# A change to a kernel

A Trainium2 kernel in Tile. Each change is traced through the code before it is run; then its result is given, and at the end why.

## The inputs

From the reference program:

~~~python
D_MODEL = 1024
BATCH = 1
SEQ = 1024
DEPTH = 1
ML_H = 4
ML_HD = D_MODEL // 8
ML_W = ML_H * ML_HD
ML_CONV = 4
ML_CHUNK = 64
ATT_H = 8
ATT_KV = 2
ATT_HD = 64
ATT_W = ATT_H * ATT_HD
WINDOW = 128
ATT_BLOCK = WINDOW
ROPE_THETA = 10000.0
MIX_W = ML_W + ATT_W
IN_COLS = 4 * ML_W + 2 * ML_H + ATT_W + 2 * ATT_KV * ATT_HD
D_FF = 2816
FFN_CONV = 3
N_MOD = 6
RMS_EPS = 1e-6
HEAD_DIM = 64
N_Q_HEADS = 8
N_KV_HEADS = 2
Q_PER_KV = N_Q_HEADS // N_KV_HEADS
ATTN_WIDTH = N_Q_HEADS * HEAD_DIM
KV_WIDTH = N_KV_HEADS * HEAD_DIM
ROPE_PAIRS = HEAD_DIM // 4
Q_BLOCK = 128
POOL_WINDOWS = (2, 4, 8, 16)
N_POOL_GROUPS = len(POOL_WINDOWS)
POOL_WIDTH = D_MODEL - ATTN_WIDTH
POOL_GROUP_DIM = POOL_WIDTH // N_POOL_GROUPS
MIX_WIDTH = ATTN_WIDTH + POOL_WIDTH
IN_WIDTH = ATTN_WIDTH + 2 * KV_WIDTH + POOL_WIDTH
D_FF_2 = ((8 * D_MODEL // 3 + 255) // 256) * 256
GRID_W = 64
EPS = 1e-6
_drawn_inputs = setup_inputs
def setup_inputs(seed=0):
    out = dict(first_inputs(seed))
    for name, value in second_inputs(seed + 1).items():
        if name != "x":
            out[name + "_2"] = value
    return out
def setup_inputs(seed=0):
    import zlib
    import numpy as np
    out = dict(_drawn_inputs(seed))
    spreads = {}
    factors = {'pre_mix_g': 3.751,
     'ml_conv_b': 8.0,
     'ml_i_b': 200.0,
     'ml_norm_g': 7.46,
     'attn_sinks': 8.0,
     'attn_norm_g': 4.042,
     'post_mix_g': 3.787,
     'pre_ffn_g': 2.773,
     'ffn_conv_b': 6.994,
     'post_ffn_g': 3.962,
     'norm1_g_2': 2.774,
     'q_norm_g_2': 8.0,
     'k_norm_g_2': 8.0,
     'pool_b_2': 6.442,
     'pool_scale_2': 3.127,
     'norm2_g_2': 7.709}
    for name, (base, spread) in spreads.items():
        noise = np.random.default_rng([zlib.crc32(name.encode()), seed]).standard_normal(out[name].shape)
        drawn = base * np.exp(spread * noise) if base else spread * noise
        out[name] = __import__('jax').numpy.asarray(drawn.astype(out[name].dtype))
    for name, factor in factors.items():
        out[name] = (out[name] * factor).astype(out[name].dtype)
    return out
~~~

## The kernel

This version passes the check below. Parts that the changes do not touch are left out, as marked.

~~~python
import math
from contextlib import ExitStack
import numpy as np
import concourse.bass as bass
import concourse.tile as tile
from concourse import mybir
F32 = mybir.dt.float32
F32R = mybir.dt.float32r
AF = mybir.ActivationFunctionType
ALU = mybir.AluOpType
AX = mybir.AxisListType
P = 128
D = 1024
S = 1024
NT = S // P
KD = D // P
FF = 2816
NP = FF // P
SLOT = 1056
NU, NW, NR = 17, 11, 3
EPS = 1e-6
NEG = -1e30
PRM = {"mlw": (0, 32), "mlb": (32, 8), "ffw": (40, 132), "ffb": (172, 44), "ang": (216, 4), "plb": (220, 4), "pls": (224, 4), "c": (228, 8), "gb": (236, 2)}
NPRM = 238
CST = {}
# ... lines 26 to 29 left out
NCST = _o
WINDOWS = (2, 4, 8, 16)
class Net:
    def __init__(self, tc, io):
        self.tc, self.nc, self.io = tc, tc.nc, io
        self.ctx = ExitStack()
        e = self.ctx.enter_context
        self.cp = e(tc.tile_pool(name="cp", bufs=1))
        self.hp = e(tc.tile_pool(name="hp", bufs=4))
        self.up = e(tc.tile_pool(name="up", bufs=NU))
        self.sp = e(tc.tile_pool(name="sp", bufs=4))
        self.ps = None
        self.dp = e(tc.tile_pool(name="dp", bufs=1, space=bass.MemoryType.DRAM))
        self.n_hi = 0
        self.uid = 0
    def nm(self, s):
        self.uid += 1
        return f"{s}_{self.uid}"
    def U(self, dt=F32, name="u"):
        return self.up.tile([P, SLOT], dt, tag="U", name=self.nm(name))
    def W(self, dt=F32, name="w"):
        return self.up.tile([P, SLOT], dt, tag="W", name=self.nm(name), bufs=NW)
    def R(self, name="r"):
        return self.up.tile([P, SLOT], F32, tag="R", name=self.nm(name), bufs=NR)
    def H(self, dt=F32R):
        return self.hp.tile([P, KD, 512], dt, tag="H", name=self.nm("h"))
    def Dps(self):
        return self.ps.tile([P, 1024], F32, tag="D", name=self.nm("d"), bufs=self.banks[0])
    def Mps(self):
        return self.ps.tile([P, 512], F32, tag="M", name=self.nm("m"), bufs=self.banks[1])
    def Fps(self):
        return self.ps.tile([P, 512], F32, tag="F", name=self.nm("f"), bufs=self.banks[2])
    def Sps(self):
        return self.ps.tile([P, 512], F32, tag="S", name=self.nm("s"), bufs=self.banks[3])
    def psum(self, d, m, f, s=0):
        if self.ps is not None:
            self.ps_ctx.close()
        self.ps_ctx = ExitStack()
        self.banks = (d, m, f, s)
        self.ps = self.ps_ctx.enter_context(self.tc.tile_pool(name=self.nm("ps"), bufs=1, space=bass.MemoryType.PSUM, reuse_waits="tile"))
    def small(self, n, name="s"):
        return self.sp.tile([P, n], F32, tag=f"s{n}", name=self.nm(name), bufs=12 if n <= 4 else 4)
    def split(self, hi, lo, src, eng=None):
        nc = self.nc
        if eng is None:
            eng = "act" if self.n_hi % 2 else "pool"
            self.n_hi += 1
        if eng == "act":
            nc.scalar.activation(hi, src, AF.Copy)
        elif eng == "dve":
            nc.vector.tensor_copy(hi, src)
        else:
            nc.gpsimd.tensor_scalar(hi, src, 1.0, 0.0, op0=ALU.mult, op1=ALU.add)
        nc.vector.tensor_tensor(lo, src, hi.bitcast(F32), op=ALU.subtract)
    def mm3(self, out, a, b, start, stop):
        nc = self.nc
        nc.tensor.matmul(out, a[0], b[0], start=start, stop=False)
        nc.tensor.matmul(out, a[0], b[1], start=False, stop=False)
        nc.tensor.matmul(out, a[1], b[0], start=False, stop=stop)
    def weights(self, items):
        self.w_items, self.w_raw, self.w_split, self.w_at = items, [], [], 0
    def w_load(self, upto):
        while len(self.w_raw) < min(upto, len(self.w_items)):
            ap = self.w_items[len(self.w_raw)]
            t = self.R("raw")
            self.nc.sync.dma_start(out=t[:, 0:ap.shape[1]], in_=ap)
            self.w_raw.append(t[:, 0:ap.shape[1]])
    def w_prep(self, upto):
        self.w_load(upto)
        while len(self.w_split) < min(upto, len(self.w_items)) and len(self.w_split) not in self.w_H:
            raw = self.w_raw[len(self.w_split)]
            n = raw.shape[1]
            hi, lo = self.W(F32R, "hi"), self.W(F32R, "lo")
            self.split(hi[:, 0:n], lo[:, 0:n], raw)
            self.w_split.append((hi[:, 0:n], lo[:, 0:n]))
    def w_next(self, ahead, raw_ahead=2):
        i = self.w_at
        self.w_at += 1
        self.w_prep(i + 1 + ahead)
        self.w_load(i + 1 + ahead + raw_ahead)
        return self.w_split[i]
    def rstd(self, ss, n, scale=1.0 / D, eps=EPS):
        r = self.small(n, "rstd")
        self.nc.gpsimd.tensor_scalar(r, ss, scale, eps, op0=ALU.mult, op1=ALU.add)
        self.nc.gpsimd.tensor_tensor(r, r, self.neghalf[:, 0:n], op=ALU.pow)
        return r
    def sumsq(self, src):
        ss = self.small(1, "ss")
        self.nc.scalar.activation(self.junk, src, AF.Square, accum_out=ss)
        return ss
    def to_hT(self, h, hT, n):
        nc = self.nc
        half, o = n // 4, (n % 4) * P
        hi, lo = hT[0][half], hT[1][half]
        for b in range(2):
            pt = self.Mps()
            for k in range(4):
                nc.tensor.transpose(pt[:, k * P:(k + 1) * P], h[:, (4 * b + k) * P:(4 * b + k + 1) * P], self.ident)
            ptv = pt.rearrange("p (k t) -> p k t", k=4)
            a, c = hi[:, 4 * b:4 * b + 4, o:o + P], lo[:, 4 * b:4 * b + 4, o:o + P]
            nc.scalar.activation(a, ptv, AF.Copy)
            nc.vector.tensor_tensor(c, ptv, a.bitcast(F32), op=ALU.subtract)
    def new_hT(self):
        hT = ([None, None], [None, None])
        return hT
    def hT_alloc(self, hT, half):
        hT[0][half] = self.H()
        hT[1][half] = self.H()
    def st(self, hT, n, k):
        o = (n % 4) * P
        return hT[0][n // 4][:, k, o:o + P], hT[1][n // 4][:, k, o:o + P]
    def mv(self, hT, half, k):
        return hT[0][half][:, k, :], hT[1][half][:, k, :]
    def form_a(self, hT, w):
        d = self.Dps()
        for half in range(2):
            for k in range(KD):
                ws = tuple(x[:, k * P:(k + 1) * P] for x in w)
                self.mm3(d[:, half * 512:(half + 1) * 512], ws, self.mv(hT, half, k), k == 0, k == KD - 1)
        return d
    def form_b(self, out, hT, n, w, per):
        N = out.shape[1]
        for k in range(KD):
            t, j = w[k // per], k % per
            self.mm3(out, self.st(hT, n, k), tuple(x[:, j * N:(j + 1) * N] for x in t), k == 0, k == KD - 1)
    def bvec(self, ap, n=1024, slot=None):
        t = (slot or self.U)(name="bv")
        self.nc.sync.dma_start(out=t[:, 0:n], in_=ap.partition_broadcast(P))
        return t[:, 0:n]
    def mod_acc(self, j):
        nc = self.nc
        acc = self.U(name="acc")[:, 0:1024]
        nc.gpsimd.memset(acc, 0.0)
        nc.sync.dma_start(out=acc[0:1], in_=self.io["b_ada"][j * D:(j + 1) * D].unsqueeze(0))
        return acc
    def mod_k(self, acc, j, k, slot):
        w = slot(name="ada")[:, 0:1024]
        self.nc.sync.dma_start(out=w, in_=self.io["w_ada"][k * P:(k + 1) * P, j * D:(j + 1) * D])
        self.nc.vector.scalar_tensor_tensor(acc, w, self.cact[:, k:k + 1], acc, op0=ALU.mult, op1=ALU.add)
# ... lines 169 to 171 left out
        ps = self.Dps()
        hs = [slice(0, 512), slice(512, 1024)]
# ... lines 174 to 208 left out
    def step(self, gen, n=1):
        for _ in range(n):
            next(gen, None)
    def mod_row(self, j, slot=None):
        return self.bvec(self.modr[j, :], slot=slot)
    def weights_in_H(self):
        hi, lo = self.H(), self.H()
        out = []
        for i in range(4):
            self.w_load(self.w_at + 3)
            raw = self.w_raw[self.w_at]
            self.w_split.append(None)
            self.w_at += 1
            a, b = (x[:, 2 * i:2 * i + 2, :].rearrange("p a b -> p (a b)") for x in (hi, lo))
            self.split(a, b, raw)
            out.append((a, b))
        return out
    def run(self):
        nc, tc, io = self.nc, self.tc, self.io
        cst = self.cp.tile([P, NCST], F32, name="cst")
        prm = self.cp.tile([P, NPRM], F32, name="prm")
# ... lines 230 to 232 left out
        C = lambda n: cst[:, CST[n][0]:CST[n][0] + CST[n][1]]
        R = lambda n: prm[:, PRM[n][0]:PRM[n][0] + PRM[n][1]]
        self.C, self.prm_of = C, R
        self.ident, self.ones = C("ident"), C("ones")
        self.neghalf = self.cp.tile([P, 16], F32, name="neghalf")
        nc.gpsimd.memset(self.neghalf, -0.5)
        self.junk = self.cp.tile([P, 1024], mybir.dt.bfloat16, name="junk")
        self.modr = self.dp.tile([6, D], F32, name="modr")
        self.vmd = self.dp.tile([NT, P, 512], F32, name="vmd")
        self.ogd = self.dp.tile([NT, P, 512], F32, name="ogd")
        self.oad = self.dp.tile([NT, P, 512], F32, name="oad")
        self.x1d = self.dp.tile([S, D], F32, name="x1d")
        self.x2d = self.dp.tile([S, D], F32, name="x2d")
        self.x3d = self.dp.tile([S, D], F32, name="x3d")
# ... lines 247 to 268 left out
        h4T, x3 = self.mixer2(h3T)
# ... lines 270 to 272 left out
    def start(self):
        nc, io = self.nc, self.io
        c = self.prm_of("c")
        self.cact = self.cp.tile([P, 8], F32, name="cact")
# ... lines 277 to 280 left out
        def load_x(n):
            x = self.U(name="x")
            nc.sync.dma_start(out=x[:, 0:1024], in_=io["x"][n * P:(n + 1) * P, :])
            xs.append(x[:, 0:1024])
            rs.append(self.rstd(self.sumsq(xs[n]), 1))
# ... lines 286 to 295 left out
        def norm(n):
            if n % 4 == 0:
                self.hT_alloc(hT, n // 4)
            nc.vector.scalar_tensor_tensor(xs[n], xs[n], rs[n], Gs, op0=ALU.mult, op1=ALU.mult)
            if n:
                nc.gpsimd.tensor_tensor(xs[n], xs[n], sh, op=ALU.add)
            else:
                nc.vector.tensor_tensor(xs[n], xs[n], shp, op=ALU.add)
                nc.scalar.activation(sh, shp, AF.Copy)
            self.to_hT(xs[n], hT, n)
# ... lines 306 to 320 left out
    def mixer1(self, hT):
        nc, io, C, R = self.nc, self.io, self.C, self.prm_of
# ... lines 323 to 326 left out
        sinkb = self.cp.tile([P, 8], F32, name="sinkb")
        nc.sync.dma_start(out=sinkb, in_=io["attn_sinks"].partition_broadcast(P))
        nsink = self.cp.tile([P, 8], F32, name="nsink")
        nc.vector.tensor_scalar(nsink, sinkb, -1.0, None, op0=ALU.mult)
        mkr = self.cp.tile([P, 640], F32R, name="mkr")
# ... lines 332 to 336 left out
        def rope1(a, b, src, n):
            G = src.shape[1]
            s4 = src.rearrange("p g (e d) -> p g e d", e=2)
            a4 = a.rearrange("p g (e d) -> p g e d", e=2)
            b4 = b.rearrange("p g (e d) -> p g e d", e=2)
            nc.vector.tensor_tensor(a4, s4, cos1[:, n, :].unsqueeze(1).unsqueeze(1).broadcast_to([P, G, 2, 32]), op=ALU.mult)
            nc.vector.tensor_tensor(b4[:, :, 0, :], s4[:, :, 1, :], nsin1[:, n, :].unsqueeze(1).broadcast_to([P, G, 32]), op=ALU.mult)
            nc.vector.tensor_tensor(b4[:, :, 1, :], s4[:, :, 0, :], sin1[:, n, :].unsqueeze(1).broadcast_to([P, G, 32]), op=ALU.mult)
            nc.gpsimd.tensor_tensor(a, a, b, op=ALU.add)
        wkv = [self.w_next(1) for _ in range(2)]
        kT = [self.U(F32R, "kT")[:, 0:1024] for _ in range(4)]
# ... lines 348 to 363 left out
        rat = self.cp.tile([P, 8], F32, name="rat")
        oT = {}
        def q_proj(n):
            qp = self.Fps()
            self.form_b(qp, hT, n, wq, 2)
            t = self.U(name="qr")
            a, b = (t[:, i * 512:i * 512 + 512].rearrange("p (g d) -> p g d", g=8) for i in range(2))
            rope1(a, b, qp.rearrange("p (g d) -> p g d", g=8), n)
            return self.q_stack(a)
        def scores(n, g, qT):
            lo = max(n - 1, 0)
            mk = maskr[1 if n else 0]
            p4 = self.U(name="p4")[:, 0:1024].rearrange("p (h k) -> p h k", h=4)
            mx, den, es = self.small(4, "mx"), self.small(4, "den"), self.small(4, "es")
            hs = slice(4 * g, 4 * g + 4)
            for pr in range(2):
                sp = self.Sps().rearrange("p (i k) -> p i k", i=2)
                for j in range(2):
                    i = 2 * pr + j
                    nc.tensor.matmul(sp[:, j], identr, mk, start=True, stop=False)
                    for e in range(2):
                        nc.tensor.matmul(sp[:, j], qT[:, 4 * g + i, :], kT[2 * g + e][:, lo * P:lo * P + 256], start=False, stop=(e == 1))
                mp = mx[:, 2 * pr:2 * pr + 2]
                nc.vector.reduce_max(mp, sp, axis=AX.X)
                nc.vector.scalar_tensor_tensor(mp, mp, -0.125, nsink[:, 4 * g + 2 * pr:4 * g + 2 * pr + 2], op0=ALU.mult, op1=ALU.min)
                for j in range(2):
                    i = 2 * pr + j
                    nc.scalar.activation(p4[:, i], sp[:, j], AF.Exp, bias=mx[:, i:i + 1], scale=0.125, accum_out=den[:, i:i + 1])
            nc.vector.tensor_tensor(es, sinkb[:, hs], mx, op=ALU.add)
            nc.scalar.activation(es, es, AF.Exp)
            nc.vector.tensor_tensor(den, den, es, op=ALU.add)
            nc.vector.reciprocal(den, den)
            nc.gpsimd.tensor_tensor(p4, p4, den.unsqueeze(2).broadcast_to([P, 4, 256]), op=ALU.mult)
            return p4
# ... lines 398 to 426 left out
        jobs = [(n, g) for n in range(NT) for g in range(2)]
        qT, p4s = {}, {}
        done = [0, 0]
        def tick():
            if done[0] < len(jobs):
                n, g = jobs[done[0]]
                p4s[n, g] = scores(n, g, qT[n])
                done[0] += 1
            if done[1] + 2 < done[0] or (done[0] == len(jobs) and done[1] < len(jobs)):
                values(*jobs[done[1]], p4s.pop(jobs[done[1]]))
                done[1] += 1
        gates = self.gates(gt)
        qT[0] = q_proj(0)
# ... lines 440 to 446 left out
        def o_proj(n, w):
            op = self.Fps()
            self.form_b(op, hT, n, w, 2)
            og = self.U(name="og")[:, 0:512]
            nc.scalar.activation(og, op, AF.Tanh, scale=0.5)
            nc.vector.scalar_tensor_tensor(og, og, 1.0, hg, op0=ALU.add, op1=ALU.mult)
            nc.sync.dma_start(out=self.ogd[n], in_=og)
# ... lines 454 to 461 left out
        wh = self.cp.tile([P, 40], F32, name="wh")
        nc.vector.tensor_scalar(wh, self.prm[:, 0:40], 0.5, None, op0=ALU.mult)
        taps = wh[:, 0:32].rearrange("p (m j) -> p m j", j=4)
        QK = {}
# ... lines 466 to 489 left out
        def at_part(n):
            oa = self.R("oa")[:, 0:512]
            nc.sync.dma_start(out=oa, in_=self.oad[n])
            oa = oa.rearrange("p (j t) -> p j t", j=4)
            ao = self.W(F32R, "ao")[:, 0:1024].rearrange("p (e j t) -> p e j t", e=2, j=4)
            self.split(ao[:, 0], ao[:, 1], oa, "act")
            y = ys[n] = self.U(name="y")[:, 0:1024]
            for half in range(2):
                hs = slice(half * 512, half * 512 + 512)
                ps = self.Fps()
                for j in range(4):
                    self.mm3(ps, (ao[:, 0, j], ao[:, 1, j]), tuple(x[:, hs] for x in wat[j]), j == 0, j == 3)
                nc.scalar.activation(y[:, hs], ps, AF.Copy, scale=rat[:, n:n + 1])
        def ml_prep(n):
            hn = ml.pop(n)
            m = self.Mps()
            for h in range(4):
                nc.tensor.transpose(m[:, h * P:(h + 1) * P], hn[:, h * P:(h + 1) * P], self.ident)
            ho = hos[n] = self.U(F32R, "ho")[:, 0:1024].rearrange("p (e j t) -> p e j t", e=2, j=4)
            mv = m.rearrange("p (j t) -> p j t", j=4)
            nc.scalar.activation(ho[:, 0], mv, AF.Copy)
            nc.vector.tensor_tensor(ho[:, 1], mv, ho[:, 0].bitcast(F32), op=ALU.subtract)
        def ml_part(n):
            ho, y = hos.pop(n), ys[n]
            xr = self.W(name="xr")[:, 0:1024]
            nc.sync.dma_start(out=xr, in_=io["x"][n * P:(n + 1) * P, :])
            for half in range(2):
                hs = slice(half * 512, half * 512 + 512)
                ps = self.Fps()
                for j in range(4):
                    self.mm3(ps, (ho[:, 0, j], ho[:, 1, j]), tuple(x[:, hs] for x in wml[j]), j == 0, j == 3)
                nc.vector.tensor_tensor(y[:, hs], y[:, hs], ps, op=ALU.add)
            r = self.rstd(self.sumsq(y), 1)
            nc.vector.scalar_tensor_tensor(y, y, r, G1, op0=ALU.mult, op1=ALU.mult)
            nc.vector.tensor_tensor(xr, xr, y, op=ALU.add)
            nc.sync.dma_start(out=self.x1d[n * P:(n + 1) * P, :], in_=xr)
            r = self.rstd(self.sumsq(xr), 1)
            nc.vector.scalar_tensor_tensor(y, xr, r, Gs2, op0=ALU.mult, op1=ALU.mult)
            nc.gpsimd.tensor_tensor(y, y, sh2, op=ALU.add)
        def tr(n):
            if n % 4 == 0:
                self.hT_alloc(h2T, n // 4)
            self.to_hT(ys.pop(n), h2T, n)
        for t in range(NT + 3):
            if t >= 3:
# ... lines 535 to 539 left out
            if 1 <= t <= NT:
                ml[t - 1] = self.ml_mid(t - 1, gates, q_of, state.pop(t - 1), st)
            if t == 2:
                o_proj(6, wo)
                o_proj(7, wo)
                wat, wml = self.weights_in_H(), self.weights_in_H()
                G1, Gs2, sh2 = (self.mod_row(j, self.W) for j in (2, 4, 3))
                at_part(0)
            if t >= 3:
                if t - 2 < NT:
                    at_part(t - 2)
                ml_part(t - 3)
            if t == NT + 2:
                for n in range(4):
                    tr(n)
        for n in range(4, NT):
            tr(n)
        return h2T
    def k_stack(self, a, kT, n):
        nc = self.nc
        ks = self.U(F32R, "ks")[:, 0:512].rearrange("p (g e r d) -> p g e r d", g=2, e=2, r=2)
        ab = a.unsqueeze(2).broadcast_to([P, 2, 2, 64])
        nc.scalar.activation(ks[:, :, 0], ab, AF.Copy)
        nc.vector.tensor_tensor(ks[:, :, 1], ab, ks[:, :, 0].bitcast(F32), op=ALU.subtract)
        m = self.Mps()
        for i in range(4):
            nc.tensor.transpose(m[:, i * P:(i + 1) * P], ks[:, i // 2, i % 2].rearrange("p r d -> p (r d)").bitcast(F32), self.ident)
        for i in range(4):
            nc.scalar.activation(kT[i][:, n * P:(n + 1) * P], m[:, i * P:(i + 1) * P], AF.Copy)
    def q_stack(self, a):
        nc = self.nc
        qs = self.U(F32R, "qs")[:, 0:1024].rearrange("p (g e d) -> p g e d", g=8, e=2)
        nc.scalar.activation(qs[:, :, 0], a, AF.Copy)
        nc.vector.tensor_tensor(qs[:, :, 1], a, qs[:, :, 0].bitcast(F32), op=ALU.subtract)
        qT = self.U(F32R, "qT")[:, 0:1024]
        for b in range(2):
            m = self.Mps()
            for i in range(4):
                nc.tensor.transpose(m[:, i * P:(i + 1) * P], qs[:, 4 * b + i].rearrange("p e d -> p (e d)").bitcast(F32), self.ident)
            nc.scalar.activation(qT[:, b * 512:b * 512 + 512], m, AF.Copy)
        return qT.rearrange("p (h t) -> p h t", h=8)
    def o_sum(self, out, ov):
        nc = self.nc
        o4 = ov.rearrange("p (j e t) -> p j e t", j=2, e=2)
        tmp = self.sp.tile([P, 256], F32, tag="C", name=self.nm("otmp"), bufs=2).rearrange("p (j t) -> p j t", j=2)
        nc.scalar.copy(tmp[0:64], o4[64:128, :, 0])
        nc.scalar.copy(tmp[64:128], o4[0:64, :, 1])
        nc.vector.tensor_tensor(out[0:64], o4[0:64, :, 0], tmp[0:64], op=ALU.add)
        nc.vector.tensor_tensor(out[64:128], o4[64:128, :, 1], tmp[64:128], op=ALU.add)
    def gates(self, gt):
        nc, ident = self.nc, self.ident
        K = 32
        u = self.U(name="gates")[0:K]
        B, M, W1, f, t, b = (u[:, i * P:(i + 1) * P] for i in range(6))
        p, row, m2, rs, dd = (u[:, i:i + n] for i, n in ((768, 1), (776, 40), (816, 1), (824, 64), (896, K)))
        A = self.cp.tile([K, P], F32, name="gateA")
        gb = self.prm_of("gb")[0:K]
        m = self.Mps()
        for i in range(2):
            nc.tensor.transpose(m[0:K, i * P:(i + 1) * P], gt[:, i], ident)
        nc.vector.tensor_scalar(B, m[0:K, 0:P], gb[:, 0:1], None, op0=ALU.add)
        nc.vector.tensor_scalar(f, m[0:K, P:2 * P], gb[:, 1:2], None, op0=ALU.add)
        nc.vector.scalar_tensor_tensor(t, f, -1.0, f, op0=ALU.mult, op1=ALU.min)
        nc.scalar.activation(t, t, AF.Exp)
        nc.scalar.activation(t, t, AF.Ln, bias=1.0)
        nc.vector.scalar_tensor_tensor(f, f, 0.0, t, op0=ALU.min, op1=ALU.subtract)
        nc.vector.tensor_tensor_scan(b, self.ones[0:K], f, 0.0, op0=ALU.mult, op1=ALU.add)
        nc.vector.tensor_tensor(B, B, b, op=ALU.subtract)
        nc.vector.tensor_tensor_scan(M, self.ones[0:K], B, NEG, op0=ALU.mult, op1=ALU.max)
        r = self.Mps()
        nc.tensor.transpose(r[0:1, 0:K], M[:, P - 1:P], ident[0:K, 0:K])
        nc.tensor.transpose(r[0:1, K:2 * K], b[:, P - 1:P], ident[0:K, 0:K])
        nc.vector.tensor_copy(rs[0:1], r[0:1, 0:64])
        nc.vector.memset(row[0:1, 0:4], 0.0)
        ch = lambda x: x.rearrange("p (c h) -> p c h", h=4)
        for h in range(4):
            nc.vector.tensor_tensor_scan(ch(row[0:1, 4:36])[:, :, h], ch(rs[0:1, 0:32])[:, :, h], ch(rs[0:1, 32:64])[:, :, h], 0.0,
                                         op0=ALU.max, op1=ALU.add)
        q = self.Mps()
        nc.tensor.transpose(q[0:K, 0:1], row[0:1, 0:K], ident[0:1, 0:1])
        nc.vector.tensor_copy(p, q[0:K, 0:1])
        nc.vector.tensor_scalar(A, M, p, -1.0, op0=ALU.max, op1=ALU.mult)
        nc.vector.tensor_scalar(W1, A, p, None, op0=ALU.add)
        nc.vector.tensor_scalar(M, B, A[:, P - 1:P], None, op0=ALU.add)
        nc.vector.tensor_tensor(t, A, b, op=ALU.subtract)
        nc.scalar.activation(m2, W1[:, P - 1:P], AF.Exp)
        nc.vector.tensor_scalar(dd, ident[0:K, 0:K], m2, None, op0=ALU.mult)
        d = self.Mps()
        nc.tensor.matmul(d[:, 4 * K:5 * K], self.ones[0:K], dd, start=True, stop=True)
        for i, x in enumerate((B, W1, M, t)):
            nc.tensor.transpose(d[:, i * K:(i + 1) * K], x, ident[0:K, 0:K])
        col = self.cp.tile([P, 5 * K], F32, name="col")
        nc.vector.tensor_copy(col, d[:, 0:5 * K])
        nc.scalar.activation(col[:, K:4 * K], col[:, K:4 * K], AF.Exp)
        cols = lambda i, c: col[:, i * K + 4 * c:i * K + 4 * c + 4]
        return A, cols
    def ml_front(self, c, gates, q_of, k_of):
        nc, C = self.nc, self.C
        A, col = gates
        w1, w2, vo = self.U(name="w1"), None, self.U(name="vo")
        W = w1[:, 0:512].rearrange("p (h t) -> p h t", h=4)
        v = vo[:, 0:516].rearrange("p (h c) -> p h c", h=4)
        nc.gpsimd.memset(v[:, :, 128:129], 1.0)
        nc.sync.dma_start(out=v[:, :, 0:128], in_=self.vmd[c].rearrange("p (h c) -> p h c", h=4))
        nc.sync.dma_start(out=vo[:, 516:1028], in_=self.ogd[c])
        ab = self.Mps()
        for h in range(4):
            nc.tensor.matmul(ab[:, h * P:(h + 1) * P], self.ident[0:32, 4 * c + h:4 * c + h + 1].broadcast_to([32, P]), A, start=True, stop=True)
        for h in range(4):
            nc.vector.scalar_tensor_tensor(W[:, h], ab[:, h * P:(h + 1) * P], col(0, c)[:, h:h + 1], C("mlmask"), op0=ALU.add, op1=ALU.min)
        nc.scalar.activation(W, W, AF.Exp)
        sm = self.Mps()
        for h in range(4):
            nc.tensor.matmul(sm[:, h * P:(h + 1) * P], k_of(h, c), q_of(h, c), start=True, stop=True)
        nc.vector.tensor_tensor(W, W, sm.rearrange("p (h t) -> p h t", h=4), op=ALU.mult)
        if c < NT - 1:
# ... lines 656 to 664 left out
    def ml_mid(self, c, gates, q_of, tiles, st):
# ... lines 666 to 668 left out
        W = w1[:, 0:512].rearrange("p (h t) -> p h t", h=4)
        num = w1[:, 512:1028].rearrange("p (h c) -> p h c", h=4)
        v = vo[:, 0:516].rearrange("p (h c) -> p h c", h=4)
        if c < NT - 1:
# ... lines 673 to 677 left out
            new = self.sp.tile([P, 516], F32, tag="C", name=self.nm("C"), bufs=2).rearrange("p (h c) -> p h c", h=4)
# ... lines 679 to 710 left out
    def ffn1(self, h2T):
        nc, io, R = self.nc, self.io, self.prm_of
        ffw = R("ffw").rearrange("p (m j) -> p m j", j=3)
        ffb = R("ffb")
        y = [None] * NT
        def up(m):
            d = self.form_a(h2T, self.w_next(2))
            z = self.U(name="z")[:, 0:1024]
            nc.scalar.activation(z, d, AF.Identity, bias=ffb[:, m:m + 1], scale=ffw[:, m, 2:3])
            for j in (1, 2):
                nc.vector.scalar_tensor_tensor(z[:, j:1024], d[:, 0:1024 - j], ffw[:, m, 2 - j:3 - j], z[:, j:1024], op0=ALU.mult, op1=ALU.add)
            return z
        def pair(p):
            g = up(p)
            nc.scalar.activation(g, g, AF.Gelu_apprx_tanh)
            v = up(NP + p)
            nc.vector.tensor_tensor(g, g, v, op=ALU.mult)
            return self.hidden(g)
        def down(hid, first, last):
            w = [self.w_next(1) for _ in hid]
            for n in range(NT):
                if first:
                    y[n] = self.U(name="y")[:, 0:1024]
                self.down_tile(y[n], hid, w, n, first)
                if last:
                    last(n)
        hids = []
        for p in range(NP):
            hids.append(pair(p))
            if p >= 2 and p % 2 == 0:
                down(hids[:2], p == 2, None)
                hids = hids[2:]
        G2 = self.mod_row(5, self.W)
        n1 = self.bvec(io["norm1_g_2"], slot=self.W)
        h3T = self.new_hT()
        def chain(n):
            r = self.rstd(self.sumsq(y[n]), 1)
            xr = self.U(name="xr")[:, 0:1024]
            nc.sync.dma_start(out=xr, in_=self.x1d[n * P:(n + 1) * P, :])
            nc.vector.scalar_tensor_tensor(y[n], y[n], r, G2, op0=ALU.mult, op1=ALU.mult)
            nc.gpsimd.tensor_tensor(xr, xr, y[n], op=ALU.add)
            nc.sync.dma_start(out=self.x2d[n * P:(n + 1) * P, :], in_=xr)
            r = self.rstd(self.sumsq(xr), 1)
            nc.vector.scalar_tensor_tensor(y[n], xr, r, n1, op0=ALU.mult, op1=ALU.mult)
            if n >= 1:
                tr(n - 1)
            if n == NT - 1:
                tr(n)
        def tr(n):
            if n % 4 == 0:
                self.hT_alloc(h3T, n // 4)
            self.to_hT(y[n], h3T, n)
        down(hids, False, chain)
        return h3T
    def hidden(self, g):
        hi, lo = self.U(F32R, "hh")[:, 0:1024], self.U(F32R, "hl")[:, 0:1024]
        self.split(hi, lo, g)
        return hi, lo
    def down_tile(self, y, hid, w, n, first):
        nc = self.nc
        ts = slice(n * P, n * P + P)
        for half in range(2):
            hs = slice(half * 512, half * 512 + 512)
            ps = self.Fps()
            for j in range(len(hid)):
                self.mm3(ps, tuple(x[:, ts] for x in hid[j]), tuple(x[:, hs] for x in w[j]), j == 0, j == len(hid) - 1)
            if first:
                nc.scalar.activation(y[:, hs], ps, AF.Copy)
            else:
                nc.vector.tensor_tensor(y[:, hs], y[:, hs], ps, op=ALU.add)
    def mixer2(self, h3T):
        nc, io, C, R = self.nc, self.io, self.C, self.prm_of
        tab = self.U(name="rope2")[:, 0:1024]
        nc.sync.dma_start(out=tab, in_=io["rope2"])
        cos2 = tab[:, 0:512].rearrange("p (n d) -> p n d", n=NT)
        sin2, nsin2 = (tab[:, i:i + 256].rearrange("p (n a d) -> p n a d", n=NT, a=2) for i in (512, 768))
        gq, gk = (self.cp.tile([P, 64], F32, name=f"g{i}") for i in "qk")
        nc.sync.dma_start(out=gq, in_=io["q_norm_g_2"].partition_broadcast(P))
        nc.sync.dma_start(out=gk, in_=io["k_norm_g_2"].partition_broadcast(P))
        def normed(src, G, g, n, scale, eps):
            s3 = src.rearrange("p (g d) -> p g d", g=G)
            t = self.U(name="qn")
            a, b = (t[:, i * 512:i * 512 + G * 64] for i in range(2))
            a3, b3 = (x.rearrange("p (g d) -> p g d", g=G) for x in (a, b))
            nc.scalar.activation(b, src, AF.Square)
            ss = self.small(G, "ssq")
            nc.vector.reduce_sum(ss, b3, axis=AX.X)
            r = self.rstd(ss, G, scale, eps)
            nc.vector.tensor_tensor(a3, s3, r.unsqueeze(2).broadcast_to([P, G, 64]), op=ALU.mult)
            nc.gpsimd.tensor_tensor(a3, a3, g.unsqueeze(1).broadcast_to([P, G, 64]), op=ALU.mult)
            a5 = a.rearrange("p (g a e d) -> p g a e d", g=G, a=2, e=2)
            b5 = b.rearrange("p (g a e d) -> p g a e d", g=G, a=2, e=2)
            bc = lambda x: x[:, n].unsqueeze(1).broadcast_to([P, G, 2, 16])
            nc.vector.tensor_tensor(b5[:, :, :, 0], a5[:, :, :, 1], bc(nsin2), op=ALU.mult)
            nc.vector.tensor_tensor(b5[:, :, :, 1], a5[:, :, :, 0], bc(sin2), op=ALU.mult)
            nc.vector.tensor_tensor(a3, a3, cos2[:, n].unsqueeze(1).broadcast_to([P, G, 64]), op=ALU.mult)
            nc.vector.tensor_tensor(a, a, b, op=ALU.add)
            return a3
        edge = C("edge")
        groups = (3, 2, 1, 0)
        us = {g: self.U(name="u")[:, 0:1040] for g in groups}
        wu = [self.w_next(0) for _ in groups]
        for g in groups:
            nc.gpsimd.memset(us[g][:, 0:8], 0.0)
            nc.gpsimd.memset(us[g][:, 1032:1040], 0.0)
        pT = [None] * 4
        def u_half(i, half):
            m = self.Fps()
            for k in range(KD):
                self.mm3(m, tuple(x[:, k * P:(k + 1) * P] for x in wu[i]), self.mv(h3T, half, k), k == 0, k == KD - 1)
            nc.scalar.activation(us[groups[i]][:, 8 + half * 512:520 + half * 512], m, AF.Copy)
        def window(g):
            w, u = WINDOWS[g], us[g]
            eng = nc.gpsimd if g >= 2 else nc.vector
            s, step = u, 1
            f = self.U(name="f")[:, 0:1040]
            while step < w:
                L = 1040 - 2 * step + 1
# ... lines 829 to 832 left out
            pl = self.U(name="pl")[:, 0:1024]
            nc.vector.scalar_tensor_tensor(pl, f[:, o:o + 1024], 1.0 / w, u[:, 8:1032], op0=ALU.mult, op1=ALU.subtract)
            for lo, eo in ((0, 0), (1024 - h, 8)):
                tmp = self.small(8, "edg")
                nc.vector.tensor_tensor(tmp[:, 0:h], f[:, o + lo:o + lo + h], edge[:, g * 16 + eo:g * 16 + eo + h], op=ALU.mult)
                nc.vector.tensor_tensor(pl[:, lo:lo + h], tmp[:, 0:h], u[:, 8 + lo:8 + lo + h], op=ALU.subtract)
            return pl
        def pooled(g, pl):
            pw = self.sp.tile([P, 128], F32, tag="C", name=self.nm("pw"), bufs=2)
            nc.sync.dma_start(out=pw, in_=io["pool_w_2"][g])
            d = self.Dps()
            for half in range(2):
                hs = slice(half * 512, half * 512 + 512)
                nc.tensor.matmul(d[:, hs], pw, pl[:, hs], start=True, stop=True)
            nc.vector.tensor_scalar(pl, d, R("plb")[:, g:g + 1], R("pls")[:, g:g + 1], op0=ALU.add, op1=ALU.mult)
            pT[g] = self.hidden(pl)
        for i in range(4):
            u_half(i, 0)
        wkv = None
        pls = {}
        for i in range(4):
            u_half(i, 1)
            pls[groups[i]] = window(groups[i])
            if i:
                pooled(groups[i - 1], pls.pop(groups[i - 1]))
        wkv = [self.w_next(1) for _ in range(2)]
        kT = [self.U(F32R, "kT")[:, 0:1024] for _ in range(4)]
        vs = [self.U(F32R, "vs")[:, 0:1024].rearrange("p (n g e d) -> p n g e d", n=4, g=2, e=2) for _ in range(2)]
        for n in range(NT):
            kp = self.Fps()[:, 0:256]
            self.form_b(kp, h3T, n, wkv, 4)
            v = vs[n // 4][:, n % 4]
            kv = kp[:, 128:256].rearrange("p (g d) -> p g d", g=2)
            nc.scalar.activation(v[:, :, 0, :], kv, AF.Copy)
            nc.vector.tensor_tensor(v[:, :, 1, :], kv, v[:, :, 0, :].bitcast(F32), op=ALU.subtract)
            a = normed(kp[:, 0:128], 2, gk, n, 1.0 / 64, EPS)
            self.k_stack(a, kT, n)
            if n == 0:
                pooled(0, pls.pop(0))
        wp = [self.w_next(0) for _ in range(4)]
        for n in range(NT):
            xr = self.U(name="x2")[:, 0:1024]
            nc.sync.dma_start(out=xr, in_=self.x2d[n * P:(n + 1) * P, :])
            self.down_tile(xr, pT, wp, n, False)
            nc.sync.dma_start(out=self.x3d[n * P:(n + 1) * P, :], in_=xr)
        wq = [self.w_next(0) for _ in range(4)]
        qT = []
        for n in range(NT):
            qp = self.Fps()
            self.form_b(qp, h3T, n, wq, 2)
            qT.append(self.q_stack(normed(qp, 8, gq, n, 1.0, 64.0 * EPS)))
        wa = [self.w_next(0) for _ in range(4)]
        x3 = []
        prev = None
        def pv(job):
            n, g, pt, ao = job
            ov = self.Fps()
            for kt in range(8):
                vk = vs[kt // 4][:, kt % 4, g].rearrange("p e d -> p (e d)")
                for e in range(2):
                    nc.tensor.matmul(ov, vk, pt[e][:, kt, :], start=(kt == 0 and e == 0), stop=(kt == 7 and e == 1))
            ot = self.sp.tile([P, 256], F32, tag="C", name=self.nm("ot"), bufs=2).rearrange("p (j t) -> p j t", j=2)
            self.o_sum(ot, ov)
            self.split(ao[:, 0, 2 * g:2 * g + 2], ao[:, 1, 2 * g:2 * g + 2], ot, "act")
            if g == 1:
                xr = self.U(name="x3")[:, 0:1024]
                nc.sync.dma_start(out=xr, in_=self.x3d[n * P:(n + 1) * P, :])
                for half in range(2):
                    hs = slice(half * 512, half * 512 + 512)
                    ps = self.Fps()
                    for j in range(4):
                        self.mm3(ps, (ao[:, 0, j], ao[:, 1, j]), tuple(x[:, hs] for x in wa[j]), j == 0, j == 3)
                    nc.vector.tensor_tensor(xr[:, hs], xr[:, hs], ps, op=ALU.add)
                x3.append(xr)
        for n in range(NT):
            ao = self.W(F32R, "ao")[:, 0:1024].rearrange("p (e j t) -> p e j t", e=2, j=4)
            for g in range(2):
                pt = (self.H(), self.H())
                for i in range(4):
                    d = self.Dps()
                    for half in range(2):
                        for e in range(2):
                            nc.tensor.matmul(d[:, half * 512:half * 512 + 512], qT[n][:, 4 * g + i], kT[2 * g + e][:, half * 512:half * 512 + 512],
                                             start=(e == 0), stop=(e == 1))
                    nmx, den = self.small(1, "nmx"), self.small(1, "den1")
                    nc.vector.reduce_max(nmx, d, axis=AX.X, negate=True)
                    pr = self.U(name="pr")[:, 0:1024]
                    nc.scalar.activation(pr, d, AF.Exp, bias=nmx, accum_out=den)
                    nc.vector.reciprocal(den, den)
                    nc.gpsimd.tensor_scalar(pr, pr, den, 0.0, op0=ALU.mult, op1=ALU.add)
                    for b in range(2):
                        m = self.Mps()
                        for k in range(4):
                            nc.tensor.transpose(m[:, k * P:(k + 1) * P], pr[:, (4 * b + k) * P:(4 * b + k + 1) * P], self.ident)
                        mv = m.rearrange("p (k t) -> p k t", k=4)
                        a, c = (x[:, 4 * b:4 * b + 4, i * P:(i + 1) * P] for x in pt)
                        nc.scalar.activation(a, mv, AF.Copy)
                        nc.vector.tensor_tensor(c, mv, a.bitcast(F32), op=ALU.subtract)
                    if i == 1 and prev is not None:
                        pv(prev)
                        prev = None
                prev = (n, g, pt, ao)
        pv(prev)
        n2 = self.bvec(io["norm2_g_2"], slot=self.W)
        h4T = self.new_hT()
        for n in range(NT):
            r = self.rstd(self.sumsq(x3[n]), 1)
            t = self.U(name="h4")[:, 0:1024]
            nc.vector.scalar_tensor_tensor(t, x3[n], r, n2, op0=ALU.mult, op1=ALU.mult)
            if n % 4 == 0:
                self.hT_alloc(h4T, n // 4)
            self.to_hT(t, h4T, n)
        return h4T, x3
    def ffn2(self, h4T, x3):
        nc, io = self.nc, self.io
        def pair(p):
            d = self.form_a(h4T, self.w_next(2))
            z = self.U(name="z")[:, 0:1024]
            nc.scalar.activation(z, d, AF.Silu)
            d = self.form_a(h4T, self.w_next(2))
            nc.vector.tensor_tensor(z, z, d, op=ALU.mult)
            return self.hidden(z)
        def down(hid, last):
            w = [self.w_next(1) for _ in hid]
            for n in range(NT):
                self.down_tile(x3[n], hid, w, n, False)
                if last:
                    nc.sync.dma_start(out=io["out"][n * P:(n + 1) * P, :], in_=x3[n])
        hids = []
        for p in range(NP):
            hids.append(pair(p))
            if p >= 2 and p % 2 == 0:
                down(hids[:2], False)
                hids = hids[2:]
        down(hids, True)
def _cols(w, m):
    k = w.shape[0] // P
    return np.ascontiguousarray(w.reshape(k, P, m, P).transpose(2, 1, 0, 3).reshape(m, P, k * P))
def _ks(w, per):
    k, n = w.shape[0] // P, w.shape[1]
    return np.ascontiguousarray(w.reshape(k // per, per, P, n).transpose(0, 2, 1, 3).reshape(k // per, P, per * n))
def _feat(v):
    return v.reshape(-1, P).T
def _rope(pos, half):
    inv = np.float32(10000.0) ** (-np.arange(half, dtype=np.float32) / np.float32(half))
    ang = (pos.astype(np.float32)[:, None] * inv[None, :].astype(np.float32)).astype(np.float32)
    return np.cos(ang), np.sin(ang)
def _tok(t):
    return t.reshape(NT, P, -1).transpose(1, 0, 2).reshape(P, -1)
def _constants():
    i, j = np.arange(P)[:, None], np.arange(256)[None, :]
    c = {
        "ident": np.eye(P), "ones": np.ones((P, P)),
        "mlmask": np.where(j[:, :P] >= i, 0.0, NEG),
    }
    e = np.zeros((4, 16))
    t = np.arange(S)
    for g, w in enumerate(WINDOWS):
# ... lines 991 to 993 left out
        e[g, 8:8 + h] = 1.0 / n[S - h:]
    c["edge"] = np.broadcast_to(e.reshape(1, 64), (P, 64))
    masks = np.concatenate([np.where(j <= i, 0.0, NEG), np.where((j <= i + P) & (j > i), 0.0, NEG)], axis=1).astype(np.float32)
    cst = np.concatenate([c[n] for n in CST], axis=1).astype(np.float32)
    pos = np.arange(S)
    co, si = _rope(pos, 32)
    rope1 = np.concatenate([_tok(co), _tok(si), _tok(-si)], axis=1)
    (cr, sr), (cc, sc) = _rope(pos // 64, 16), _rope(pos % 64, 16)
    s = np.concatenate([sr, sc], axis=1)
    rope2 = np.concatenate([_tok(np.concatenate([cr, cr, cc, cc], axis=1)), _tok(s), _tok(-s)], axis=1)
    return cst, masks, rope1.astype(np.float32), rope2.astype(np.float32)
def _arrays(inputs):
    a = {n: np.asarray(v) for n, v in inputs.items()}
    a = {n: (v if n in ("x", "c") else v[0]) for n, v in a.items()}
    w = a["w_in"]
    w2 = a["w_in_2"]
    up = a["w_up"].reshape(D, 2, NP, P).transpose(0, 2, 1, 3).reshape(D, 2 * FF)
    gu = np.stack([a["w_gate_2"].reshape(D, NP, P), a["w_up_2"].reshape(D, NP, P)], axis=2).reshape(D, 2 * FF)
    cst, masks, rope1, rope2 = _constants()
    prm = np.concatenate([
# ... lines 1014 to 1016 left out
        np.stack([np.tile(a[n], P // 4) for n in ("ml_i_b", "ml_f_b")], axis=1)], axis=1)
    u = _cols(w2[:, 768:1280], 4)[::-1]
    out = {
        "x": a["x"][0], "w_ada": a["w_ada"], "b_ada": a["b_ada"], "cst": cst, "masks": masks, "rope1": rope1, "rope2": rope2, "prm": prm,
        "w_kvg": _ks(np.concatenate([w[:, 2568:2824], w[:, 2048:2056]], axis=1), 4), "w_q": _ks(w[:, 2056:2568], 2),
        "w_v": _ks(w[:, 1024:1536], 2), "w_o": _ks(w[:, 1536:2048], 2), "w_qk": _cols(w[:, 0:1024], 8),
        "w_out": a["w_out"], "w_up": _cols(up, 44), "w_down": a["w_down"],
# ... lines 1024 to 1031 left out
def build(tc, io):
    Net(tc, io).run()
def kernel(**inputs):
    import concourse.bacc as bacc
    from concourse.bass_utils import run_bass_kernel_spmd
    nc = bacc.Bacc("TRN2", target_bir_lowering=False, num_devices=1)
    arrays = _arrays(inputs)
    io = {n: nc.dram_tensor(n, v.shape, mybir.dt.from_np(v.dtype), kind="ExternalInput").ap() for n, v in arrays.items()}
    io["out"] = nc.dram_tensor("out", (S, D), F32, kind="ExternalOutput").ap()
    with tile.TileContext(nc) as tc:
        build(tc, io)
    r = run_bass_kernel_spmd(nc, [arrays], core_ids=[0])
    return r.results[0]["out"].reshape(1, S, D)
~~~

## The check

Each version is built for the chip and then run in the instruction-level simulator with its race detector on. The run must end, and the outputs must be finite and agree with the reference within bounds. A version can fail by a data race, a semaphore race, a deadlock, NaN or inf, wrong values, a read of memory that it has not written, or a refusal by the build. The simulator fills memory that was never written with NaN and refuses most reads of bytes that still belong to an earlier tile. Tile gives a tile its slot at its first write; tiles of one tag take their slots in the order in which the code first writes them, while other ready work may be reordered; a deadlock over slots is found when the kernel is built.

## Change 1, to the kernel above

~~~diff
--- before.py
+++ after.py
@@ -788,15 +788,15 @@
         nc.sync.dma_start(out=gq, in_=io["q_norm_g_2"].partition_broadcast(P))
         nc.sync.dma_start(out=gk, in_=io["k_norm_g_2"].partition_broadcast(P))
         def normed(src, G, g, n, scale, eps):
-            s3 = src.rearrange("p (g d) -> p g d", g=G)
             t = self.U(name="qn")
             a, b = (t[:, i * 512:i * 512 + G * 64] for i in range(2))
             a3, b3 = (x.rearrange("p (g d) -> p g d", g=G) for x in (a, b))
-            nc.scalar.activation(b, src, AF.Square)
+            nc.scalar.activation(a, src, AF.Copy)
+            nc.scalar.activation(b, a, AF.Square)
             ss = self.small(G, "ssq")
             nc.vector.reduce_sum(ss, b3, axis=AX.X)
             r = self.rstd(ss, G, scale, eps)
-            nc.vector.tensor_tensor(a3, s3, r.unsqueeze(2).broadcast_to([P, G, 64]), op=ALU.mult)
+            nc.vector.tensor_tensor(a3, a3, r.unsqueeze(2).broadcast_to([P, G, 64]), op=ALU.mult)
             nc.gpsimd.tensor_tensor(a3, a3, g.unsqueeze(1).broadcast_to([P, G, 64]), op=ALU.mult)
             a5 = a.rearrange("p (g a e d) -> p g a e d", g=G, a=2, e=2)
             b5 = b.rearrange("p (g a e d) -> p g a e d", g=G, a=2, e=2)
@@ -876,16 +876,37 @@
             self.down_tile(xr, pT, wp, n, False)
             nc.sync.dma_start(out=self.x3d[n * P:(n + 1) * P, :], in_=xr)
         wq = [self.w_next(0) for _ in range(4)]
-        qT = []
-        for n in range(NT):
+        qT, prs, pts, aos = {}, {}, {}, []
+        def q_proj(n):
             qp = self.Fps()
             self.form_b(qp, h3T, n, wq, 2)
-            qT.append(self.q_stack(normed(qp, 8, gq, n, 1.0, 64.0 * EPS)))
-        wa = [self.w_next(0) for _ in range(4)]
-        x3 = []
-        prev = None
-        def pv(job):
-            n, g, pt, ao = job
+            qT[n] = self.q_stack(normed(qp, 8, gq, n, 1.0, 64.0 * EPS))
+        def scores(n, g, i):
+            d = self.Dps()
+            for half in range(2):
+                for e in range(2):
+                    nc.tensor.matmul(d[:, half * 512:half * 512 + 512], qT[n][:, 4 * g + i], kT[2 * g + e][:, half * 512:half * 512 + 512],
+                                     start=(e == 0), stop=(e == 1))
+            nmx, den = self.small(1, "nmx"), self.small(1, "den1")
+            nc.vector.reduce_max(nmx, d, axis=AX.X, negate=True)
+            pr = self.U(name="pr")[:, 0:1024]
+            nc.scalar.activation(pr, d, AF.Exp, bias=nmx, accum_out=den)
+            nc.vector.reciprocal(den, den)
+            nc.gpsimd.tensor_scalar(pr, pr, den, 0.0, op0=ALU.mult, op1=ALU.add)
+            return pr
+        def turn(pr, pt, i):
+            for b in range(2):
+                m = self.Mps()
+                for k in range(4):
+                    nc.tensor.transpose(m[:, k * P:(k + 1) * P], pr[:, (4 * b + k) * P:(4 * b + k + 1) * P], self.ident)
+                mv = m.rearrange("p (k t) -> p k t", k=4)
+                a, c = (x[:, 4 * b:4 * b + 4, i * P:(i + 1) * P] for x in pt)
+                nc.scalar.activation(a, mv, AF.Copy)
+                nc.vector.tensor_tensor(c, mv, a.bitcast(F32), op=ALU.subtract)
+        def pv(n, g, pt):
+            if g == 0:
+                aos.append((self.W if n < 3 else self.U)(F32R, "ao")[:, 0:1024].rearrange("p (e j t) -> p e j t", e=2, j=4))
+            ao = aos[n]
             ov = self.Fps()
             for kt in range(8):
                 vk = vs[kt // 4][:, kt % 4, g].rearrange("p e d -> p (e d)")
@@ -894,54 +915,47 @@
             ot = self.sp.tile([P, 256], F32, tag="C", name=self.nm("ot"), bufs=2).rearrange("p (j t) -> p j t", j=2)
             self.o_sum(ot, ov)
             self.split(ao[:, 0, 2 * g:2 * g + 2], ao[:, 1, 2 * g:2 * g + 2], ot, "act")
-            if g == 1:
-                xr = self.U(name="x3")[:, 0:1024]
-                nc.sync.dma_start(out=xr, in_=self.x3d[n * P:(n + 1) * P, :])
-                for half in range(2):
-                    hs = slice(half * 512, half * 512 + 512)
-                    ps = self.Fps()
-                    for j in range(4):
-                        self.mm3(ps, (ao[:, 0, j], ao[:, 1, j]), tuple(x[:, hs] for x in wa[j]), j == 0, j == 3)
-                    nc.vector.tensor_tensor(xr[:, hs], xr[:, hs], ps, op=ALU.add)
-                x3.append(xr)
-        for n in range(NT):
-            ao = self.W(F32R, "ao")[:, 0:1024].rearrange("p (e j t) -> p e j t", e=2, j=4)
-            for g in range(2):
-                pt = (self.H(), self.H())
-                for i in range(4):
-                    d = self.Dps()
-                    for half in range(2):
-                        for e in range(2):
-                            nc.tensor.matmul(d[:, half * 512:half * 512 + 512], qT[n][:, 4 * g + i], kT[2 * g + e][:, half * 512:half * 512 + 512],
-                                             start=(e == 0), stop=(e == 1))
-                    nmx, den = self.small(1, "nmx"), self.small(1, "den1")
-                    nc.vector.reduce_max(nmx, d, axis=AX.X, negate=True)
-                    pr = self.U(name="pr")[:, 0:1024]
-                    nc.scalar.activation(pr, d, AF.Exp, bias=nmx, accum_out=den)
-                    nc.vector.reciprocal(den, den)
-                    nc.gpsimd.tensor_scalar(pr, pr, den, 0.0, op0=ALU.mult, op1=ALU.add)
-                    for b in range(2):
-                        m = self.Mps()
-                        for k in range(4):
-                            nc.tensor.transpose(m[:, k * P:(k + 1) * P], pr[:, (4 * b + k) * P:(4 * b + k + 1) * P], self.ident)
-                        mv = m.rearrange("p (k t) -> p k t", k=4)
-                        a, c = (x[:, 4 * b:4 * b + 4, i * P:(i + 1) * P] for x in pt)
-                        nc.scalar.activation(a, mv, AF.Copy)
-                        nc.vector.tensor_tensor(c, mv, a.bitcast(F32), op=ALU.subtract)
-                    if i == 1 and prev is not None:
-                        pv(prev)
-                        prev = None
-                prev = (n, g, pt, ao)
-        pv(prev)
-        n2 = self.bvec(io["norm2_g_2"], slot=self.W)
+        jobs = [(n, g, i) for n in range(NT) for g in range(2) for i in range(4)]
+        LAG = 2
+        q_proj(0)
+        for t in range(len(jobs) + LAG + 1):
+            if t < len(jobs):
+                prs[t] = scores(*jobs[t])
+            if LAG <= t < len(jobs) + LAG:
+                n, g, i = jobs[t - LAG]
+                if i == 0:
+                    pts[n, g] = (self.H(), self.H())
+                turn(prs.pop(t - LAG), pts[n, g], i)
+            if t > LAG and jobs[t - LAG - 1][2] == 3:
+                n, g, _ = jobs[t - LAG - 1]
+                pv(n, g, pts.pop((n, g)))
+            if t % 8 == 3 and t // 8 + 1 < NT:
+                q_proj(t // 8 + 1)
+        wa = [self.w_next(0) for _ in range(4)]
+        n2 = self.bvec(io["norm2_g_2"], slot=self.R)
         h4T = self.new_hT()
-        for n in range(NT):
-            r = self.rstd(self.sumsq(x3[n]), 1)
-            t = self.U(name="h4")[:, 0:1024]
-            nc.vector.scalar_tensor_tensor(t, x3[n], r, n2, op0=ALU.mult, op1=ALU.mult)
+        x3, h4 = [], {}
+        def tr(n):
             if n % 4 == 0:
                 self.hT_alloc(h4T, n // 4)
-            self.to_hT(t, h4T, n)
+            self.to_hT(h4.pop(n), h4T, n)
+        for n in range(NT):
+            xr = self.U(name="x3")[:, 0:1024]
+            x3.append(xr)
+            nc.sync.dma_start(out=xr, in_=self.x3d[n * P:(n + 1) * P, :])
+            ao = aos[n]
+            for half in range(2):
+                hs = slice(half * 512, half * 512 + 512)
+                ps = self.Fps()
+                for j in range(4):
+                    self.mm3(ps, (ao[:, 0, j], ao[:, 1, j]), tuple(x[:, hs] for x in wa[j]), j == 0, j == 3)
+                nc.vector.tensor_tensor(xr[:, hs], xr[:, hs], ps, op=ALU.add)
+            r = self.rstd(self.sumsq(xr), 1)
+            t = h4[n] = self.U(name="h4")[:, 0:1024]
+            nc.vector.scalar_tensor_tensor(t, xr, r, n2, op0=ALU.mult, op1=ALU.mult)
+            if n:
+                tr(n - 1)
+        tr(NT - 1)
         return h4T, x3
     def ffn2(self, h4T, x3):
         nc, io = self.nc, self.io
~~~

### Trace

1. The diff, in order.
 - `normed`: drops `s3`; adds `nc.scalar.activation(a, src, AF.Copy)`; squares and scales from `a` (tag U, columns 0 to G*64) instead of the PSUM source (tag F).
 - The query loop becomes `q_proj(n)`, which reads `h3T` (tag H), `wq` (tag W) and a tag F bank, and writes U tiles `qn`, `qs`, `qT`.
 - `scores` and `turn` split the old inner loop: tag D, tag M, small tiles, U tile `pr`, H pair `pt`.
 - `pv` allocates `ao` from W for n < 3, otherwise from U; the output product leaves `pv`.
 - A new pipelined loop with `LAG = 2` calls scores, turn, pv and `q_proj`.
 - `wa` is split after that loop; `n2` moves from W to R; a final loop forms `x3`, `h4` and the transposes.

2. `normed`. ScalarE may read PSUM and write SBUF, and `a` is F32. For keys, `src` is `kp[:, 0:128]`, G = 2, so `a` is 128 columns; for queries 512. `b` starts at column 512, so the halves do not overlap. `a` is written by the Copy before `AF.Square` and the VectorE multiply read it, and Tile orders these accesses. The multiply in place keeps one access pattern. The values are unchanged.

3. W slots, `NW` = 11. `wq` takes 4 pairs = 8, and `ao` for n = 0, 1, 2 takes 3, total 11. `wa` needs 8 and comes after the loop, when every reader of `wq` (last at `q_proj(7)`) is earlier in the code. It closes: 8 + 3 = 11 again with `wa`. The order of `self.w_items` use, `wq` then `wa`, is unchanged.

4. R slots, `NR` = 3. The fourth `w_next(0)` for `wa` leaves two raws loaded ahead and unsplit. `n2` takes the third slot once the raw of `wa[3]` has been split. In `ffn2`, `w_next(2)` loads a third raw before splitting, and that one can take the slot of `n2`, whose readers are all in the preceding loop. This closes.

5. U slots, `NU` = 17. At t = 51, `q_proj(7)`: `tab` 1, `kT` 4, `vs` 2, `ao` 3 to 5 (3 tiles), `qT[6]`, then `qn`, `qs`, `qT[7]`, and at most 3 `pr`: 7 + 3 + 4 + 3 = 17. Waiting for the first of these `pr` is possible since its `turn` call comes before this projection in the code. In the final loop at n = 3: `x3` 4, `ao` 5, `h4` 2 = 11. This count closes provided that `turn` can make progress.

6. Can `turn` make progress? It writes the pair `pts[n, g] = (self.H(), self.H())`. The pool is `hp`, `bufs=4`, and `H()` gives no override, so tag H has four slots. `h3T` was built in `ffn1` with `self.hT_alloc(h3T, n // 4)` at n = 0 and n = 4, each time taking two H tiles, hi and lo. So `h3T` holds all four slots.

7. Who reads `h3T` last? `self.form_b(qp, h3T, n, wq, 2)` reads `hT[0][n // 4]` and `hT[1][n // 4]`. Half 0 is last read by `q_proj(3)`, half 1 by `q_proj(7)`. Before the change all eight projections ran before the first `pt`, so the four slots could be released for the pairs. Now the calls are at `if t % 8 == 3 and t // 8 + 1 < NT`: `q_proj(1)` at t = 3, `q_proj(2)` at t = 11, `q_proj(3)` at t = 19, `q_proj(4)` at t = 27, `q_proj(7)` at t = 51.

8. First trips. Before t = 0, `q_proj(0)`. t = 0 and 1: `scores` for jobs 0 and 1. t = 2: `scores` for job 2, then t - LAG = 0, i = 0, so `pts[0, 0]` is made and `turn` writes it through `nc.scalar.activation(a, mv, AF.Copy)`. That first write needs an H slot. None is free: half 0 still has readers in `q_proj(1)`, `q_proj(2)`, `q_proj(3)`; half 1 in `q_proj(4)` to `q_proj(7)`. The earliest release follows the matmuls of `q_proj(3)`.

9. Can reordering rescue it, with the matmuls of `q_proj(3)` moved ahead of `turn` for job 0? Those matmuls write only `qp`, tag F, and need no U tile themselves. Tag F is first written in code order: `qp` of 0, `qp` of 1 (t = 3), then `ov` of `pv(0, 0)`, called when `jobs[t - 3][2] == 3`, so t = 6, then `ov` of `pv(0, 1)` at t = 10, `qp` of 2 at t = 11, and only later `qp` of 3. The first write to `ov` is the matmul with `pt[e][:, kt, :]` as moving operand, which reads what the four `turn` calls write to `pts[0, 0]`. So `qp` of 3 waits behind `ov(0, 0)` in its tag, `ov(0, 0)` waits for `pt`, `pt` waits for an H slot, and the slot waits for `qp` of 3. The number of F banks does not matter, since the order itself closes the cycle.

10. Tag U gives a second stop. The tiles `pr` of jobs 0 to 19 precede `qn` of `q_proj(3)` in U, and none can be released while `turn` for job 0 is blocked. With `tab`, `kT` and `vs` at 7, only 10 slots remain, so the `pr` sequence stops well before job 19. The same stop arises for tag M, whose blocked transposes precede those of `q_stack` in later projections.

11. A middle trip and the last confirm the intent needs slots that do not exist: at t = 27 half 1 of `h3T` still holds two H slots while two pairs alternate; only after t = 51 are all four available to `pt`. Even so, from t = 19 one pair at a time would fit; the fatal part is the span from t = 2 to t = 19, where zero slots are free.

12. The final loop, briefly. `h4T` takes H slots after all `pt` readers; `self.x3d` is written by the earlier loop and read by DMA, an order Tile tracks through the DRAM tile. `tr(n - 1)` pops an `h4` already written. No further fault appears there. The PSUM bank counts come from `mixer1`, partly left out, and do not bear on the cycle.

13. Forecast. The values and the W, R and U budgets hold on paper, but the first write of `pts[0, 0]` waits for an H slot held by `h3T`, whose release needs `q_proj(3)`, which stands behind `pv(0, 0)` in tag F. The cycle holds on every schedule and should be found when the kernel is built, as a deadlock over slots, before any value is computed.

Verdict before the run: it deadlocks (chance of passing: 3 in 100).

### Result

The version deadlocked.

~~~text
DeadlockException: Deadlock detected!
Tile raw_2097_13005 (needed by I-13006, InstDMACopy from kernel.py::95) is waiting for a slot of tag 'R' of pool 'up' (bufs=3); all of that tag's slots are held by raw_1552_10443, raw_1555_10449, raw_2094_12999.
Tile h_1576_10542 (needed by I-10549, InstActivation from kernel.py::904) is waiting for a slot of tag 'H' of pool 'hp' (bufs=4); all of that tag's slots are held by h_1332_9075, h_1333_9076, h_1370_9261, h_1371_9262.
Tile m_1584_10570 (needed by I-10571, InstMatmult from kernel.py::901) is waiting for a slot of tag 'M' of pool 'ps_478' (bufs=2); all of that tag's slots are held by m_1578_10544, m_1579_10551.
Tile d_1606_10691 (needed by I-10692, InstMatmult from kernel.py::888) is waiting for a slot of tag 'D' of pool 'ps_478' (bufs=2); all of that tag's slots are held by d_1594_10639, d_1600_10665.
If the tiles on a line above must be live at the same time, raise bufs= for their tag or give some of them another tag.
  line 1055, in kernel: with tile.TileContext(nc) as tc:
~~~

## Trying a fix

Steps 6 to 9 found it: h_1332, h_1333, h_1370 and h_1371, the four H slots, match h3T, and h_1576 is the first pt tile. The waits in tags M, D and R follow. Half 0 must have its last projection before the first turn.

~~~diff
--- before.py
+++ after.py
@@ -918,5 +918,6 @@
         jobs = [(n, g, i) for n in range(NT) for g in range(2) for i in range(4)]
         LAG = 2
-        q_proj(0)
+        for n in range(4):
+            q_proj(n)
         for t in range(len(jobs) + LAG + 1):
             if t < len(jobs):
@@ -930,5 +931,5 @@
                 n, g, _ = jobs[t - LAG - 1]
                 pv(n, g, pts.pop((n, g)))
-            if t % 8 == 3 and t // 8 + 1 < NT:
+            if t % 8 == 3 and 4 <= t // 8 + 1 < NT:
                 q_proj(t // 8 + 1)
         wa = [self.w_next(0) for _ in range(4)]
~~~

Projections 0 to 3 release two H slots before the first turn; one pair fits until q_proj(7) releases half 1. The first turn of a group then waits for a pv later in the code, which needs neither its M nor its H tile. In code order tag U holds at most 7 + 4 + 3 = 14 early and 17 at t = 51. The new risk is that reordered wait; pool sizes and values stay unchanged. Chance of passing: 87 in 100.

The patched version passed the check.

The run confirms that two H slots, released by projections 0 to 3, suffice for the first groups; it was not run on a chip. The patch cures the fault for the check. It gives up interleaving projections 1 to 3 with the scores, and until `q_proj(7)` one pair at a time fits, so the overlap of one group's `turn` with the previous group's `pv` is lost there. The U counts are counts in code order that the run does not measure.

## Why change 1 failed

Tile gives a slot at the first write, and tiles of one tag are first written in code order. The last readers of half 0 of `h3T` therefore cannot stand behind a tag F tile whose matmuls need an H slot that this half still holds. The original kernel was protected by a full query loop before the first `pt`, so all four slots could be released for the pairs.

On a chip. The build stops while the instructions are being ordered, so no program exists and nothing reaches a chip.

The trace in hindsight. The forecast was right, and steps 6 to 9 decided it.

Step 10 is false where it says of the `pr` tiles that "none can be released while `turn` for job 0 is blocked". Job 0's transposes write M banks and need no H slot. By name order both of its banks, `m_1578` and `m_1579`, were allocated, so that one `pr` can be freed. The message prints no line for U, so the second stop drawn there was not reported. The M part of step 10 agrees with the `m_1584` line.

The remark in step 11 that one pair at a time would fit after half 0 is finished is what the patched version relies on. It has no such cycle, since projections 0 to 3 precede the loop and 4 to 7 need only half 1.

To carry over. When projections are moved into the loop that consumes them, find the last reader of their input tiles and look for an earlier first write in the loop that needs a slot of that same tag when no other slot can come free. If there is one, follow the other tags' code order to see whether that reader can get ahead. An earlier first write is harmless while other slots of the tag can serve it, as for `q_proj(4)` to `q_proj(7)` in the patched version.
